# A change to a kernel

A Trainium2 kernel in Tile. Each change is traced through the code before it is run; then its result is given, and at the end why.

## The inputs

From the reference program:

~~~python
D_MODEL = 1024
BATCH = 1
SEQ = 256
DEPTH = 2
N_MIXERS = 2
N_HEADS = 8
HEAD_DIM = D_MODEL // N_HEADS
ATTN_WIDTH = N_HEADS * HEAD_DIM
BLOCK = 256
TOPK_BLOCKS = 3
QUERY_CHUNK = 32
CONV_WIDTH = 3
D_FF = int(math.ceil((8 * D_MODEL / 3) / 256) * 256)
N_ATTN_LAYERS = (DEPTH + 1) // 2
N_CONV_LAYERS = DEPTH // 2
EPS = 1e-6
kernel_name = "hybrid_moba_shortconv_adaln"
_drawn_inputs = setup_inputs
def setup_inputs(seed: int = 0) -> dict:
    key = jax.random.key(seed)
    ks = jax.random.split(key, 16)
    f32 = jnp.float32
    nrm = lambda k, shape, s: (jax.random.normal(k, shape, f32) * s)
    return {
        "x": nrm(ks[0], (BATCH, SEQ, D_MODEL), 1.0),
        "c": nrm(ks[1], (BATCH, D_MODEL), 1.0),
        "w_ada": nrm(ks[2], (DEPTH, D_MODEL, 6 * D_MODEL), 0.5 * D_MODEL ** -0.5),
        "b_ada": nrm(ks[3], (DEPTH, 6 * D_MODEL), 0.02),
        "norm_mix": 1.0 + nrm(ks[4], (DEPTH, D_MODEL), 0.02),
        "norm_ffn": 1.0 + nrm(ks[5], (DEPTH, D_MODEL), 0.02),
        "w_qkv": nrm(ks[6], (N_ATTN_LAYERS, D_MODEL, 3 * ATTN_WIDTH), D_MODEL ** -0.5),
        "w_o": nrm(ks[7], (N_ATTN_LAYERS, ATTN_WIDTH, D_MODEL), ATTN_WIDTH ** -0.5),
        "q_gain": 1.0 + nrm(ks[8], (N_ATTN_LAYERS, HEAD_DIM), 0.02),
        "k_gain": 1.0 + nrm(ks[9], (N_ATTN_LAYERS, HEAD_DIM), 0.02),
        "w_in": nrm(ks[10], (N_CONV_LAYERS, D_MODEL, 3 * D_MODEL), D_MODEL ** -0.5),
        "conv_w": nrm(ks[11], (N_CONV_LAYERS, CONV_WIDTH, D_MODEL), CONV_WIDTH ** -0.5),
        "w_out": nrm(ks[12], (N_CONV_LAYERS, D_MODEL, D_MODEL), D_MODEL ** -0.5),
        "w_gate_up": nrm(ks[13], (DEPTH, D_MODEL, 2 * D_FF), D_MODEL ** -0.5),
        "w_down": nrm(ks[14], (DEPTH, D_FF, D_MODEL), D_FF ** -0.5),
    }
def setup_inputs(seed=0):
    import zlib
    import numpy as np
    out = dict(_drawn_inputs(seed))
    spreads = {}
    factors = {'norm_mix': 4.619, 'norm_ffn': 6.491, 'q_gain': 8.0, 'k_gain': 8.0}
    for name, (base, spread) in spreads.items():
        noise = np.random.default_rng([zlib.crc32(name.encode()), seed]).standard_normal(out[name].shape)
        drawn = base * np.exp(spread * noise) if base else spread * noise
        out[name] = __import__('jax').numpy.asarray(drawn.astype(out[name].dtype))
    for name, factor in factors.items():
        out[name] = (out[name] * factor).astype(out[name].dtype)
    return out
~~~

## The kernel

This version passes the check below.

~~~python
from contextlib import ExitStack
import concourse.bass as bass
import concourse.tile as tile
from concourse import mybir
from concourse._compat import with_exitstack
from concourse.masks import make_identity
F32 = mybir.dt.float32
F32R = mybir.dt.float32r
AF = mybir.ActivationFunctionType
ALU = mybir.AluOpType
AX = mybir.AxisListType
P = 128
S = 256
D = 1024
KD = D // P
H = 8
HD = 128
DEPTH = 2
D_FF = 2816
KF = D_FF // P
CW = 256
EPS = 1e-6
MASKED = -1e30
SH_M, SC_M, G_M, SH_F, SC_F, G_F = range(6)
@with_exitstack
def trunk_kernel(ctx: ExitStack, tc: tile.TileContext, x, c, w_ada, b_ada, norm_mix, norm_ffn, w_qkv, w_o,
                 q_gain, k_gain, w_in, conv_w, w_out, w_gate_up, w_down, out):
    nc = tc.nc
    const = ctx.enter_context(tc.tile_pool(name="const", bufs=1))
    wpool = ctx.enter_context(tc.tile_pool(name="wpool", bufs=1))
    act = ctx.enter_context(tc.tile_pool(name="act", bufs=1))
    tmp = ctx.enter_context(tc.tile_pool(name="tmp", bufs=2))
    psum = ctx.enter_context(tc.tile_pool(name="psum", bufs=1, space=bass.MemoryType.PSUM))
    def ps_gemm(name):
        return psum.tile([P, 2, CW], F32, tag="gemm", name=name, bufs=4)
    def ps_misc(name):
        return psum.tile([P, 512], F32, tag="misc", name=name, bufs=2)
    def ps_alt(name):
        return psum.tile([P, 512], F32, tag="alt", name=name, bufs=2)
    crow = const.tile([KD, P], F32, name="crow")
    nc.sync.dma_start(crow, c[0].rearrange("(j p) -> j p", p=P))
    ident = const.tile([P, P], F32, name="ident")
    make_identity(nc, ident)
    one = const.tile([P, 1], F32, name="one")
    nc.vector.memset(one, 1.0)
    inv_d = const.tile([P, 1], F32, name="inv_d")
    nc.vector.memset(inv_d, 1.0 / D)
    eps = const.tile([P, 1], F32, name="eps")
    nc.vector.memset(eps, EPS)
    causal = const.tile([P, P], F32, name="causal")
    nc.gpsimd.memset(causal, 0.0)
    nc.gpsimd.affine_select(out=causal, in_=causal, pattern=[[-1, P]], compare_op=ALU.is_ge, fill=MASKED, base=0,
                            channel_multiplier=1)
    mask_r = const.tile([P, P], F32R, name="mask_r")
    ident_r = const.tile([P, P], F32R, name="ident_r")
    def columns(rows, n, name):
        dst = const.tile([P, n], F32, name=name)
        ps = ps_misc(name + "_ps")
        nc.tensor.transpose(ps[:, :n], rows[:n], ident[:n, :n])
        nc.vector.tensor_copy(dst, ps[:, :n])
        return dst
    c_ps = ps_misc("c_ps")
    nc.tensor.transpose(c_ps[:, :KD], crow, ident[:KD, :KD])
    sc = const.tile([P, KD], F32, name="sc")
    nc.scalar.activation(sc, c_ps[:, :KD], AF.Silu)
    def load(src, nk, ncol, name):
        wf = wpool.tile([P, 8, CW], F32, tag="wf", name=name, bufs=5)
        flat = wf.rearrange("p k c -> p (k c)")[:, :nk * ncol].rearrange("p (k c) -> p k c", c=ncol)
        nc.sync.dma_start(flat, src.rearrange("(k p) c -> p k c", p=P))
        return flat
    def prep(src, nk, name):
        wf = load(src, nk, CW, "wf_" + name)
        wh = wpool.tile([P, 8, CW], F32R, tag="wh", name="wh_" + name, bufs=3)
        wl = wpool.tile([P, 8, CW], F32R, tag="wl", name="wl_" + name, bufs=3)
        split_w(wf, wh, wl, nk)
        return wh, wl
    def split_w(wf, wh, wl, nk):
        half = nk // 2
        for a, b in ((0, half), (half, nk)):
            nc.scalar.activation(wh[:, a:b], wf[:, a:b], AF.Copy)
            nc.vector.tensor_sub(wl[:, a:b], wf[:, a:b], wh[:, a:b].bitcast(F32))
    mod = const.tile([P, DEPTH * 48], F32, name="mod")
    acc_of = {}
    def ada_piece(l, part, i):
        w = load(w_ada[l, i * 256:(i + 1) * 256, part * D:(part + 1) * D], 2, D, f"wa_{l}_{part}_{i}")
        if i == 0:
            acc_of[l, part] = tmp.tile([P, D], F32, tag="acc", name=f"acc_{l}_{part}")
        acc = acc_of[l, part]
        for kk in range(2):
            k = 2 * i + kk
            if k == 0:
                nc.vector.tensor_scalar(acc, w[:, kk], sc[:, k:k + 1], None, op0=ALU.mult)
            else:
                nc.vector.scalar_tensor_tensor(acc, w[:, kk], sc[:, k:k + 1], acc, op0=ALU.mult, op1=ALU.add)
        if i == 3:
            ps = ps_misc(f"mod_ps_{l}_{part}")
            for j in range(KD):
                nc.tensor.matmul(ps[:, j:j + 1], acc[:, j * P:(j + 1) * P], one, start=True, stop=True)
            col = l * 48 + part * KD
            nc.vector.tensor_add(mod[:, col:col + KD], ps[:, :KD], b_cols[:, col:col + KD])
            if part in (SC_M, SC_F):
                g = v_cols[:, (0 if part == SC_M else 16) + l * KD:][:, :KD]
                nc.vector.scalar_tensor_tensor(mod[:, col:col + KD], mod[:, col:col + KD], 1.0, g,
                                               op0=ALU.add, op1=ALU.mult)
    def mcol(l, part, k):
        i = l * 48 + part * KD + k
        return mod[:, i:i + 1]
    def ada_block(part, b):
        return load(w_ada[0, :, part * D + b * CW:][:, :CW], KD, CW, f"wa0_{part}_{b}")
    first = ada_block(SC_M, 0)
    brow = const.tile([DEPTH * 48, P], F32, name="brow")
    nc.sync.dma_start(brow, b_ada.rearrange("l (j p) -> (l j) p", p=P))
    vrow = const.tile([58, P], F32, name="vrow")
    nc.sync.dma_start(vrow[0:16], norm_mix.rearrange("l (j p) -> (l j) p", p=P))
    nc.sync.dma_start(vrow[16:32], norm_ffn.rearrange("l (j p) -> (l j) p", p=P))
    nc.sync.dma_start(vrow[32:56], conv_w[0].rearrange("w (j p) -> (w j) p", p=P))
    nc.sync.dma_start(vrow[56:57], q_gain)
    nc.sync.dma_start(vrow[57:58], k_gain)
    x_tok = act.tile([P, 2, D], F32, tag="zh", name="x_tok")
    nc.sync.dma_start(x_tok, x[0].rearrange("(t p) d -> p t d", p=P))
    nc.vector.tensor_copy(mask_r, causal)
    nc.vector.tensor_copy(ident_r, ident)
    b_cols = columns(brow, DEPTH * 48, "b_cols")
    v_cols = columns(vrow, 58, "v_cols")
    qg = const.tile([P, 1], F32, name="qg")
    nc.vector.tensor_scalar(qg, v_cols[:, 56:57], HD ** -0.5, None, op0=ALU.mult)
    kg = v_cols[:, 57:58]
    def conv_col(j, k):
        return v_cols[:, 32 + j * KD + k:][:, :1]
    chunks = []
    def add(key, src, nk=KD):
        chunks.append(("w", key, src, nk))
    def ada(l, part):
        return [("a", l, part, i) for i in range(4)]
    def mix(adas, ws):
        done = 0
        for i, w in enumerate(ws):
            chunks.append(w)
            want = (len(adas) * (i + 1)) // len(ws)
            chunks.extend(adas[done:want])
            done = want
    def w(key, src, nk=KD):
        return ("w", key, src, nk)
    qkv = []
    for n, t in ((1, "k"), (2, "v")):
        for j in range(4):
            qkv.append(w((t, j), w_qkv[0][:, n * D + j * CW:][:, :CW]))
    mix(ada(0, G_M) + ada(0, SH_F) + ada(0, SC_F), qkv + [w(("o", j), w_o[0][:, j * CW:][:, :CW]) for j in range(4)])
    def ffn_chunks(l):
        gu, dn = [], []
        for j in range(KF // 2):
            gu.append(w(("g", l, j), w_gate_up[l][:, j * CW:][:, :CW]))
            gu.append(w(("u", l, j), w_gate_up[l][:, D_FF + j * CW:][:, :CW]))
        for j in range(4):
            for i, (a, n) in enumerate(((0, 8), (8, 8), (16, 6))):
                dn.append(w(("d", l, j, i), w_down[l][a * P:(a + n) * P, j * CW:(j + 1) * CW], n))
        return gu, dn
    gu, dn = ffn_chunks(0)
    mix(ada(0, G_F) + ada(1, SH_M) + ada(1, SC_M), gu)
    mix(ada(1, G_M), dn)
    cin = []
    for j in range(4):
        for n, t in ((1, "cg"), (2, "cu"), (0, "cb")):
            cin.append(w((t, j), w_in[0][:, n * D + j * CW:][:, :CW]))
    mix(ada(1, SH_F) + ada(1, SC_F), cin + [w(("co", j), w_out[0][:, j * CW:][:, :CW]) for j in range(4)])
    gu, dn = ffn_chunks(1)
    mix(ada(1, G_F), gu)
    mix([], dn)
    ready = {}
    pos = [0]
    order = [i for i, ch in enumerate(chunks) if ch[0] == "w"]
    place = {chunks[i][1]: n for n, i in enumerate(order)}
    AHEAD = 2
    def produce(upto):
        while pos[0] < len(chunks) and pos[0] <= upto:
            ch = chunks[pos[0]]
            if ch[0] == "a":
                ada_piece(*ch[1:])
            else:
                ready[ch[1]] = prep(ch[2], ch[3], "_".join(map(str, ch[1])))
            pos[0] += 1
    def get(key):
        n = place[key]
        produce(order[min(n + AHEAD, len(order) - 1)])
        return ready.pop(key)
    def mm3(ps, lhs, rhs, first, last):
        (ah, al), (bh, bl) = lhs, rhs
        nc.tensor.matmul(ps, ah, bh, start=first, stop=False, skip_group_check=True)
        nc.tensor.matmul(ps, ah, bl, start=False, stop=False, skip_group_check=True)
        nc.tensor.matmul(ps, al, bh, start=False, stop=last, skip_group_check=True)
    def feat_gemm(parts, xs, nk):
        xh, xl = xs
        for k in range(nk):
            for ps, (wh, wl) in parts:
                for o in range(2):
                    cs = slice(o * P, (o + 1) * P)
                    mm3(ps[:, o], (wh[:, k, cs], wl[:, k, cs]), (xh[:, k], xl[:, k]),
                        k == 0 and o == 0, k == nk - 1)
    def tok_gemm(parts, xs, nk):
        xh, xl = xs
        for k in range(nk):
            for ps, (wh, wl) in parts:
                for t in range(2):
                    ts = slice(t * P, (t + 1) * P)
                    mm3(ps[:, t], (xh[:, k, ts], xl[:, k, ts]), (wh[:, k], wl[:, k]),
                        k == 0 and t == 0, k == nk - 1)
    def new_pair(tag, name, nk):
        return (act.tile([P, nk, S], F32R, tag=tag + "h", name=name + "h"),
                act.tile([P, nk, S], F32R, tag=tag + "l", name=name + "l"))
    xT = act.tile([P, KD, S], F32, name="xT")
    def rstd_rows(r, name):
        ps = ps_misc(name)
        for t in range(2):
            nc.tensor.transpose(ps[:, t * P:(t + 1) * P], r[:, t:t + 1].to_broadcast([P, P]), ident)
        return ps[:, :S]
    def modulated_tile(hs, l, sh, scl, rows, k, name):
        t = tmp.tile([P, S], F32, tag="t", name="t_" + name, bufs=3)
        nc.vector.scalar_tensor_tensor(t, xT[:, k], mcol(l, scl, k), rows, op0=ALU.mult, op1=ALU.mult)
        nc.scalar.activation(hs[0][:, k], t, AF.Identity, bias=mcol(l, sh, k))
        nc.vector.scalar_tensor_tensor(hs[1][:, k], t, mcol(l, sh, k), hs[0][:, k].bitcast(F32),
                                       op0=ALU.add, op1=ALU.subtract)
    def modulated(l, sh, scl, rows, name):
        hs = new_pair("h", name, KD)
        for k in range(KD):
            modulated_tile(hs, l, sh, scl, rows, k, f"{name}_{k}")
        return hs
    class Norm:
        def __init__(self, name):
            self.name, self.n = name, 0
        def take(self, k):
            sq = tmp.tile([P, S], F32, tag="sq", name=f"sq_{self.name}_{k}", bufs=3)
            nc.scalar.activation(sq, xT[:, k], AF.Square)
            if self.n == 0:
                self.sum = sq
            elif self.n < KD - 1:
                s = tmp.tile([P, S], F32, tag="ssum", name=f"ss_{self.name}_{k}")
                nc.gpsimd.tensor_tensor(s, self.sum, sq, op=ALU.add)
                self.sum = s
            else:
                self.last = sq
            self.n += 1
        def rows(self):
            ps = ps_misc("ms_" + self.name)
            for t in range(2):
                ts = slice(t * P, (t + 1) * P)
                nc.tensor.matmul(ps[:, t:t + 1], self.sum[:, ts], inv_d, start=True, stop=False)
                nc.tensor.matmul(ps[:, t:t + 1], self.last[:, ts], inv_d, start=False, stop=True)
            sd = tmp.tile([P, 2], F32, tag="sd", name="sd_" + self.name)
            nc.scalar.activation(sd, ps[:, :2], AF.Sqrt, bias=eps)
            r = tmp.tile([P, 2], F32, tag="rs", name="rs_" + self.name)
            nc.vector.reciprocal(r, sd)
            return rstd_rows(r, "rr_" + self.name)
    def residual(ps, l, gate, k):
        nc.vector.scalar_tensor_tensor(xT[:, k], ps, mcol(l, gate, k), xT[:, k], op0=ALU.mult, op1=ALU.add)
    def out_proj(keys, xs, l, gate, done):
        for j, ks in enumerate(keys):
            pss = [psum.tile([P, S], F32, tag="gemm", name=f"op_{ks[0][0]}_{l}_{j}_{o}", bufs=4) for o in range(2)]
            base = 0
            total = sum(nk for _, nk in ks)
            for key, nk in ks:
                wh, wl = get(key)
                for o in range(2):
                    cs = slice(o * P, (o + 1) * P)
                    for k in range(nk):
                        mm3(pss[o], (wh[:, k, cs], wl[:, k, cs]), (xs[0][:, base + k], xs[1][:, base + k]),
                            base + k == 0, base + k == total - 1)
                base += nk
            for o in range(2):
                residual(pss[o], l, gate, 2 * j + o)
                done(2 * j + o)
    def split(dst, k, src, name, psum_src=False):
        nc.scalar.activation(dst[0][:, k], src, AF.Copy)
        nc.vector.tensor_sub(dst[1][:, k], src, dst[0][:, k].bitcast(F32))
    def ffn(l, rows, done):
        hs = modulated(l, SH_F, SC_F, rows, f"f{l}")
        av = new_pair("a", f"a{l}", KF)
        for j in range(KF // 2):
            pg, pu = ps_gemm(f"pg_{l}_{j}"), ps_gemm(f"pu_{l}_{j}")
            if j == 0:
                feat_gemm([(pg, get(("g", l, j))), (pu, get(("u", l, j)))], hs, KD)
            else:
                feat_gemm([(pg, get(("g", l, j)))], hs, KD)
                feat_gemm([(pu, get(("u", l, j)))], hs, KD)
            s = tmp.tile([P, 2, S], F32, tag="s", name=f"s_{l}_{j}")
            nc.scalar.activation(s, pg, AF.Silu)
            a = tmp.tile([P, 2, S], F32, tag="a", name=f"a_{l}_{j}")
            nc.vector.tensor_mul(a, s, pu)
            split(av, slice(2 * j, 2 * j + 2), a, f"{l}_{j}")
        out_proj([[(("d", l, j, i), n) for i, n in enumerate((8, 8, 6))] for j in range(4)], av, l, G_F, done)
    def mod_block(ps, part, b):
        col = part * KD + 2 * b
        m = mod[:, col:col + 2]
        nc.vector.tensor_add(m, ps, b_cols[:, col:col + 2])
        if part == SC_M:
            nc.vector.scalar_tensor_tensor(m, m, 1.0, v_cols[:, 2 * b:2 * b + 2], op0=ALU.add, op1=ALU.mult)
    def on_vector(part, b, w):
        acc = tmp.tile([P, 2, P], F32, tag="t", name=f"acc_{part}_{b}", bufs=3)
        for k in range(KD):
            for o in range(2):
                wo = w[:, k, o * P:(o + 1) * P]
                if k == 0:
                    nc.vector.tensor_scalar(acc[:, o], wo, sc[:, k:k + 1], None, op0=ALU.mult)
                else:
                    nc.vector.scalar_tensor_tensor(acc[:, o], wo, sc[:, k:k + 1], acc[:, o], op0=ALU.mult, op1=ALU.add)
        ps = ps_misc(f"mod_ps_{part}_{b}")
        for o in range(2):
            nc.tensor.matmul(ps[:, o:o + 1], acc[:, o], one, start=True, stop=True)
        mod_block(ps[:, :2], part, b)
    def on_tensor(part, b, w):
        ps = ps_alt(f"mod_ps_{part}_{b}")
        for k in range(KD):
            nc.tensor.matmul(ps[:, :CW], sc[:, k:k + 1].to_broadcast([P, P]), w[:, k], start=k == 0, stop=k == KD - 1)
        cols = tmp.tile([P, 2], F32, tag="mx", name=f"cols_{part}_{b}")
        for o in range(2):
            diag = tmp.tile([P, P], F32, tag="sqh", name=f"diag_{part}_{b}_{o}")
            nc.vector.scalar_tensor_tensor(diag, ps[:, o * P:(o + 1) * P], 1.0, ident, op0=ALU.mult, op1=ALU.mult,
                                           accum_out=cols[:, o:o + 1])
        mod_block(cols, part, b)
    def x_features(b):
        ps = ps_alt(f"xT_ps_{b}")
        for kk in range(2):
            for t in range(2):
                nc.tensor.transpose(ps[:, kk * S + t * P:][:, :P], x_tok[:, t, (2 * b + kk) * P:][:, :P], ident)
        nc.scalar.activation(xT[:, 2 * b:2 * b + 2], ps.rearrange("p (k s) -> p k s", s=S), AF.Copy)
    hs = new_pair("h", "m0", KD)
    pqs = [ps_gemm(f"pq_{j}") for j in range(4)]
    on_tensor(SC_M, 0, first)
    ssq = const.tile([P, 2], F32, name="ssq0")
    for t in range(2):
        sq = tmp.tile([P, D], F32, tag="acc", name=f"sq0_{t}")
        nc.scalar.activation(sq, x_tok[:, t], AF.Square, accum_out=ssq[:, t:t + 1])
    std = const.tile([P, 2], F32, name="std0")
    nc.scalar.activation(std, ssq, AF.Sqrt, bias=eps, scale=1.0 / D)
    rstd0 = const.tile([P, 2], F32, name="rstd0")
    nc.vector.reciprocal(rstd0, std)
    x_features(0)
    rows0 = rstd_rows(rstd0, "rr_0")
    on_tensor(SH_M, 0, ada_block(SH_M, 0))
    for b in range(4):
        wf = load(w_qkv[0][b * CW:(b + 1) * CW, 0:D], 2, D, f"wf_q_{b}")
        wh = wpool.tile([P, 8, CW], F32R, tag="wh", name=f"wh_q_{b}", bufs=3)
        wl = wpool.tile([P, 8, CW], F32R, tag="wl", name=f"wl_q_{b}", bufs=3)
        for kk in range(2):
            modulated_tile(hs, 0, SH_M, SC_M, rows0, 2 * b + kk, f"m0_{2 * b + kk}")
        split_w(wf.rearrange("p k (j c) -> p (k j) c", c=CW), wh, wl, 8)
        for kk in range(2):
            k = 2 * b + kk
            for j in range(4):
                for t in range(2):
                    ts = slice(t * P, (t + 1) * P)
                    mm3(pqs[j][:, t], (hs[0][:, k, ts], hs[1][:, k, ts]), (wh[:, 4 * kk + j], wl[:, 4 * kk + j]),
                        k == 0 and t == 0, k == KD - 1)
            if kk == 0 and b < 3:
                x_features(b + 1)
                on_vector(SC_M, b + 1, ada_block(SC_M, b + 1))
                on_tensor(SH_M, b + 1, ada_block(SH_M, b + 1))
    qT = act.tile([P, 2, H, S], F32, tag="ah", name="qkT")
    vp = act.tile([P, 2 * D + H * 3 * P], F32, tag="al", name="vp")
    v_sb = vp[:, :2 * D].rearrange("p (t d) -> p t d", d=D)
    probs = vp[:, 2 * D:].rearrange("p (h s) -> p h s", s=3 * P)
    rq = const.tile([P, 4, 2, 2], F32, name="rq")
    def tok_rstd(dst, src, name):
        ss = tmp.tile([P, 4], F32, tag="ss", name="ss_" + name)
        for t in range(2):
            for h in range(2):
                sq = tmp.tile([P, HD], F32, tag="sqh", name=f"sqh_{name}_{t}{h}")
                nc.scalar.activation(sq, src[:, t, h * HD:(h + 1) * HD], AF.Square,
                                     accum_out=ss[:, 2 * t + h:2 * t + h + 1])
        sd = tmp.tile([P, 4], F32, tag="sd4", name="sd_" + name)
        nc.scalar.activation(sd, ss, AF.Sqrt, bias=eps, scale=1.0 / HD)
        nc.vector.reciprocal(dst, sd)
    def to_features(n, j, src):
        name = f"{n}_{j}"
        tk = tmp.tile([P, 2, CW], F32, tag="s", name="tk_" + name)
        if n == 0:
            tok_rstd(rq[:, j].rearrange("p t h -> p (t h)"), src, name)
            nc.scalar.activation(tk, src, AF.Copy)
        else:
            rk = tmp.tile([P, 4], F32, tag="rk", name="rk_" + name)
            tok_rstd(rk, src, name)
            for t in range(2):
                for h in range(2):
                    cs = slice(h * HD, (h + 1) * HD)
                    nc.vector.tensor_scalar(tk[:, t, cs], src[:, t, cs], rk[:, 2 * t + h:2 * t + h + 1], None,
                                            op0=ALU.mult)
        pt = ps_misc("pt_" + name)
        for h in range(2):
            for t in range(2):
                nc.tensor.transpose(pt[:, h * S + t * P:][:, :P], tk[:, t, h * HD:(h + 1) * HD], ident)
        nc.scalar.activation(qT[:, n, 2 * j:2 * j + 2], pt.rearrange("p (h s) -> p h s", s=S), AF.Copy,
                             scale=kg if n else qg)
    def softmax(h):
        q, k = qT[:, 0, h], qT[:, 1, h]
        ps = ps_alt(f"s_{h}")
        nc.tensor.matmul(ps[:, 0:P], q[:, 0:P], k[:, 0:P], start=True, stop=False, skip_group_check=True)
        nc.tensor.matmul(ps[:, P:3 * P], q[:, P:S], k, start=False, stop=False, skip_group_check=True)
        nc.tensor.matmul(ps[:, 0:P], ident_r, mask_r, start=False, stop=True, skip_group_check=True)
        nc.tensor.matmul(ps[:, 2 * P:3 * P], ident_r, mask_r, start=False, stop=True, skip_group_check=True)
        mx = tmp.tile([P, 2], F32, tag="mx", name=f"mx_{h}")
        nb = tmp.tile([P, 2], F32, tag="nb", name=f"nb_{h}")
        sums = tmp.tile([P, 2], F32, tag="sums", name=f"sums_{h}")
        rs = tmp.tile([P, 2], F32, tag="rsm", name=f"rsm_{h}")
        pr = tmp.tile([P, 3 * P], F32, tag="a", name=f"pr_{h}")
        spans = (slice(0, P), slice(P, 3 * P))
        for t, sp in enumerate(spans):
            nc.vector.reduce_max(mx[:, t:t + 1], ps[:, sp], axis=AX.X)
        r = rq[:, h // 2, :, h % 2]
        nc.vector.scalar_tensor_tensor(nb, mx, -1.0, r, op0=ALU.mult, op1=ALU.mult)
        for t, sp in enumerate(spans):
            nc.scalar.activation(pr[:, sp], ps[:, sp], AF.Exp, bias=nb[:, t:t + 1], scale=r[:, t:t + 1],
                                 accum_out=sums[:, t:t + 1])
        nc.vector.reciprocal(rs, sums)
        for t, sp in enumerate(spans):
            nc.vector.tensor_scalar(pr[:, sp], pr[:, sp], rs[:, t:t + 1], None, op0=ALU.mult)
        pt = ps_misc(f"prt_{h}")
        for i in range(3):
            nc.tensor.transpose(pt[:, i * P:(i + 1) * P], pr[:, i * P:(i + 1) * P], ident)
        nc.scalar.activation(probs[:, h], pt[:, :3 * P], AF.Copy)
    for j in range(4):
        to_features(0, j, pqs[j])
    for j in range(4):
        pk = ps_gemm(f"pk_{j}")
        tok_gemm([(pk, get(("k", j)))], hs, KD)
        to_features(1, j, pk)
        for h in (2 * j, 2 * j + 1):
            softmax(h)
    ov = new_pair("z", "ov", H)
    for j in range(4):
        pv = ps_gemm(f"pv_{j}")
        tok_gemm([(pv, get(("v", j)))], hs, KD)
        nc.scalar.activation(v_sb[:, :, j * CW:(j + 1) * CW], pv, AF.Copy)
        for h in (2 * j, 2 * j + 1):
            po = ps_misc(f"po_{h}")
            cs = slice(h * HD, (h + 1) * HD)
            nc.tensor.matmul(po[:, :S], v_sb[:, 0, cs], probs[:, h, :S], start=True, stop=False)
            nc.tensor.matmul(po[:, P:S], v_sb[:, 1, cs], probs[:, h, S:], start=False, stop=True)
            split(ov, h, po[:, :S], f"o{h}")
    n0 = Norm("n0")
    out_proj([[(("o", j), KD)] for j in range(4)], ov, 0, G_M, n0.take)
    n1 = Norm("n1")
    ffn(0, n0.rows(), n1.take)
    hs = modulated(1, SH_M, SC_M, n1.rows(), "m1")
    zv = new_pair("z", "zv", KD)
    ups = [act.tile([P, 2, S + 2], F32, tag=f"up{i}", name=f"up{i}") for i in range(2)]
    for u in ups:
        nc.vector.memset(u[:, :, 0:2], 0.0)
    for j in range(4):
        pc, pu, pb = ps_gemm(f"pc_{j}"), ps_gemm(f"pu_{j}"), ps_gemm(f"pb_{j}")
        wc, wu = get(("cg", j)), get(("cu", j))
        feat_gemm([(pc, wc), (pu, wu)], hs, KD)
        cg = tmp.tile([P, 2, S], F32, tag="s", name=f"cg_{j}")
        nc.scalar.activation(cg, pc, AF.Copy)
        up = ups[j % 2]
        nc.vector.tensor_mul(up[:, :, 2:], cg, pu)
        feat_gemm([(pb, get(("cb", j)))], hs, KD)
        y = tmp.tile([P, 2, S], F32, tag="a", name=f"y_{j}")
        for o in range(2):
            k = 2 * j + o
            nc.scalar.activation(y[:, o], up[:, o, 0:S], AF.Copy, scale=conv_col(0, k))
            for i in (1, 2):
                nc.vector.scalar_tensor_tensor(y[:, o], up[:, o, i:i + S], conv_col(i, k), y[:, o],
                                               op0=ALU.mult, op1=ALU.add)
        z = tmp.tile([P, 2, S], F32, tag="s", name=f"z_{j}")
        nc.vector.tensor_mul(z, y, pb)
        split(zv, slice(2 * j, 2 * j + 2), z, f"z{j}")
    n2 = Norm("n2")
    out_proj([[(("co", j), KD)] for j in range(4)], zv, 1, G_M, n2.take)
    of = out[0].rearrange("(t p) d -> p t d", p=P)
    o_sb = {}
    def store(k):
        ps = ps_misc(f"out_ps_{k}")
        for t in range(2):
            nc.tensor.transpose(ps[:, t * P:(t + 1) * P], xT[:, k, t * P:(t + 1) * P], ident)
        j, o = divmod(k, 2)
        if o == 0:
            o_sb[j] = tmp.tile([P, 2, 2 * P], F32, tag="s", name=f"osb_{j}")
        nc.scalar.activation(o_sb[j][:, :, o * P:(o + 1) * P], ps[:, :S].rearrange("p (t f) -> p t f", t=2), AF.Copy)
        if j == 3:
            nc.sync.dma_start(of[:, :, k * P:(k + 1) * P], o_sb[j][:, :, o * P:(o + 1) * P])
        elif o == 1:
            nc.sync.dma_start(of[:, :, j * 2 * P:(j + 1) * 2 * P], o_sb[j])
    ffn(1, n2.rows(), store)
_INS = ["x", "c", "w_ada", "b_ada", "norm_mix", "norm_ffn", "w_qkv", "w_o", "q_gain", "k_gain", "w_in", "conv_w",
        "w_out", "w_gate_up", "w_down"]
_OUTS = [((1, S, D), "float32")]
def kernel(**inputs):
    import numpy as _np
    import concourse.bacc as _bacc
    import concourse.tile as _tile
    from concourse import mybir as _mybir
    from concourse.bass_utils import run_bass_kernel_spmd as _run
    nc = _bacc.Bacc("TRN2", target_bir_lowering=False, num_devices=1)
    arrays, args = {}, []
    for name in _INS:
        a = _np.ascontiguousarray(inputs[name])
        arrays[f"in_{name}_dram"] = a
        args.append(nc.dram_tensor(f"in_{name}_dram", a.shape, _mybir.dt.from_np(a.dtype), kind="ExternalInput").ap())
    for i, (shape, dtype) in enumerate(_OUTS):
        dt = _mybir.dt.from_np(_np.dtype(dtype))
        args.append(nc.dram_tensor(f"out_{i}_dram", shape, dt, kind="ExternalOutput").ap())
    with _tile.TileContext(nc) as tc:
        trunk_kernel(tc, *args)
    r = _run(nc, [arrays], core_ids=[0])
    return r.results[0]["out_0_dram"]
~~~

## The check

Each version is built for the chip and then run in the instruction-level simulator with its race detector on. The run must end, and the outputs must be finite and agree with the reference within bounds. A version can fail by a data race, a semaphore race, a deadlock, NaN or inf, wrong values, a read of memory that it has not written, or a refusal by the build. The simulator fills memory that was never written with NaN and refuses most reads of bytes that still belong to an earlier tile. Tile gives a tile its slot at its first write; tiles of one tag take their slots in the order in which the code first writes them, while other ready work may be reordered; a deadlock over slots is found when the kernel is built. The race detector takes semaphore waits and drains, with what follows from them, as order. Queue order serves between TensorE's matmuls and transposes, except in the row-tile case below; on another engine it does not order a compute instruction's write after an earlier compute instruction's read, whatever the distance. It also counts as data races, when nothing orders them, two engines on one PSUM bank and 32-partition quadrant, reads included; two matmuls from different row tiles of one tiling mode into one bank and quadrant; and two Pool instructions in which different Q7 cores both read or both write the same 16 partitions, the cores being counted from each operand's start partition. A wait on an engine's compute instruction covers its earlier compute instructions. Most reads of SBUF or PSUM bytes last written under another tensor's name are refused, padding included.

## Change 1, to the kernel above

~~~diff
--- before.py
+++ after.py
@@ -35,6 +35,8 @@
         return psum.tile([P, 2, CW], F32, tag="gemm", name=name, bufs=4)
     def ps_misc(name):
         return psum.tile([P, 512], F32, tag="misc", name=name, bufs=2)
+    def ps_alt2(name):
+        return psum.tile([P, 2, CW], F32, tag="alt", name=name, bufs=2)
     def ps_alt(name):
         return psum.tile([P, 512], F32, tag="alt", name=name, bufs=2)
     crow = const.tile([KD, P], F32, name="crow")
@@ -116,7 +118,8 @@
     nc.sync.dma_start(vrow[32:56], conv_w[0].rearrange("w (j p) -> (w j) p", p=P))
     nc.sync.dma_start(vrow[56:57], q_gain)
     nc.sync.dma_start(vrow[57:58], k_gain)
-    x_tok = act.tile([P, 2, D], F32, tag="zh", name="x_tok")
+    x_flat = act.tile([P, KD * (S + 2)], F32, tag="zh", name="x_tok")
+    x_tok = x_flat[:, :2 * D].rearrange("p (t d) -> p t d", d=D)
     nc.sync.dma_start(x_tok, x[0].rearrange("(t p) d -> p t d", p=P))
     nc.vector.tensor_copy(mask_r, causal)
     nc.vector.tensor_copy(ident_r, ident)
@@ -145,7 +148,8 @@
     for n, t in ((1, "k"), (2, "v")):
         for j in range(4):
             qkv.append(w((t, j), w_qkv[0][:, n * D + j * CW:][:, :CW]))
-    mix(ada(0, G_M) + ada(0, SH_F) + ada(0, SC_F), qkv + [w(("o", j), w_o[0][:, j * CW:][:, :CW]) for j in range(4)])
+    mix(ada(0, G_M) + ada(0, SC_F), qkv)
+    mix(ada(0, SH_F), [w(("o", j), w_o[0][:, j * CW:][:, :CW]) for j in range(4)])
     def ffn_chunks(l):
         gu, dn = [], []
         for j in range(KF // 2):
@@ -162,7 +166,8 @@
     for j in range(4):
         for n, t in ((1, "cg"), (2, "cu"), (0, "cb")):
             cin.append(w((t, j), w_in[0][:, n * D + j * CW:][:, :CW]))
-    mix(ada(1, SH_F) + ada(1, SC_F), cin + [w(("co", j), w_out[0][:, j * CW:][:, :CW]) for j in range(4)])
+    mix(ada(1, SC_F), cin)
+    mix(ada(1, SH_F), [w(("co", j), w_out[0][:, j * CW:][:, :CW]) for j in range(4)])
     gu, dn = ffn_chunks(1)
     mix(ada(1, G_F), gu)
     mix([], dn)
@@ -207,6 +212,14 @@
     def new_pair(tag, name, nk):
         return (act.tile([P, nk, S], F32R, tag=tag + "h", name=name + "h"),
                 act.tile([P, nk, S], F32R, tag=tag + "l", name=name + "l"))
+    RAW = KD * (S + 2)
+    def wide_pair(name):
+        flat = [act.tile([P, RAW], F32R, tag="z" + p, name=name + p) for p in "hl"]
+        return (tuple(f[:, :KD * S].rearrange("p (k s) -> p k s", s=S) for f in flat),
+                tuple(f.rearrange("p (k s) -> p k s", s=S + 2) for f in flat))
+    def raw_in(pair):
+        flat = [t.rearrange("p k s -> p (k s)") for t in pair]
+        return tuple(f[:, KF * S - RAW:].rearrange("p (k s) -> p k s", s=S + 2) for f in flat)
     xT = act.tile([P, KD, S], F32, name="xT")
     def rstd_rows(r, name):
         ps = ps_misc(name)
@@ -225,8 +238,8 @@
             modulated_tile(hs, l, sh, scl, rows, k, f"{name}_{k}")
         return hs
     class Norm:
-        def __init__(self, name):
-            self.name, self.n = name, 0
+        def __init__(self, name, l, sh, scl, raw):
+            self.name, self.n, self.l, self.sh, self.scl, self.raw = name, 0, l, sh, scl, raw
         def take(self, k):
             sq = tmp.tile([P, S], F32, tag="sq", name=f"sq_{self.name}_{k}", bufs=3)
             nc.scalar.activation(sq, xT[:, k], AF.Square)
@@ -239,6 +252,16 @@
             else:
                 self.last = sq
             self.n += 1
+            rh, rl = self.raw
+            a = mcol(self.l, self.scl, k)
+            nc.scalar.activation(rh[:, k, :S], xT[:, k], AF.Copy, scale=a)
+            nc.vector.scalar_tensor_tensor(rl[:, k, :S], xT[:, k], a, rh[:, k, :S].bitcast(F32), op0=ALU.mult,
+                                           op1=ALU.subtract)
+            if k == KD - 1:
+                i = self.l * 48 + self.sh * KD
+                sh = mod[:, i:i + KD].unsqueeze(2).to_broadcast([P, KD, 2])
+                nc.scalar.activation(rh[:, :, S:], sh, AF.Copy)
+                nc.vector.tensor_sub(rl[:, :, S:], sh, rh[:, :, S:].bitcast(F32))
         def rows(self):
             ps = ps_misc("ms_" + self.name)
             for t in range(2):
@@ -249,7 +272,9 @@
             nc.scalar.activation(sd, ps[:, :2], AF.Sqrt, bias=eps)
             r = tmp.tile([P, 2], F32, tag="rs", name="rs_" + self.name)
             nc.vector.reciprocal(r, sd)
-            return rstd_rows(r, "rr_" + self.name)
+            rows = tmp.tile([P, S], F32, tag="rrow", name="rrow_" + self.name, bufs=1)
+            nc.scalar.activation(rows, rstd_rows(r, "rr_" + self.name), AF.Copy)
+            return rows
     def residual(ps, l, gate, k):
         nc.vector.scalar_tensor_tensor(xT[:, k], ps, mcol(l, gate, k), xT[:, k], op0=ALU.mult, op1=ALU.add)
     def out_proj(keys, xs, l, gate, done):
@@ -271,20 +296,43 @@
     def split(dst, k, src, name, psum_src=False):
         nc.scalar.activation(dst[0][:, k], src, AF.Copy)
         nc.vector.tensor_sub(dst[1][:, k], src, dst[0][:, k].bitcast(F32))
-    def ffn(l, rows, done):
+    def raw_gemm(keys, raw, rows, name):
+        pss = [[psum.tile([P, S + 2], F32, tag="gemm", name=f"raw_{name}_{i}{o}", bufs=4) for o in range(2)]
+               for i in range(2)]
+        ws = [get(k) for k in keys]
+        for k in range(KD):
+            for ps, (wh, wl) in zip(pss, ws):
+                for o in range(2):
+                    cs = slice(o * P, (o + 1) * P)
+                    mm3(ps[o], (wh[:, k, cs], wl[:, k, cs]), (raw[0][:, k], raw[1][:, k]), k == 0, k == KD - 1)
+        res = []
+        for i, tag in enumerate("sa"):
+            y = tmp.tile([P, 2, S], F32, tag=tag, name=f"rawy_{name}_{i}")
+            b = tmp.tile([P, 2], F32, tag="rawb", name=f"rawb_{name}_{i}")
+            for o in range(2):
+                nc.vector.tensor_copy(b[:, o:o + 1], pss[i][o][:, S:S + 1])
+                nc.vector.tensor_mul(y[:, o], pss[i][o][:, :S], rows)
+            res.append((y, b))
+        return res
+    def ffn(l, norm, av, done):
+        rows = norm.rows()
         hs = modulated(l, SH_F, SC_F, rows, f"f{l}")
-        av = new_pair("a", f"a{l}", KF)
         for j in range(KF // 2):
-            pg, pu = ps_gemm(f"pg_{l}_{j}"), ps_gemm(f"pu_{l}_{j}")
             if j == 0:
-                feat_gemm([(pg, get(("g", l, j))), (pu, get(("u", l, j)))], hs, KD)
+                (s, bs), (a, ba) = raw_gemm([("g", l, j), ("u", l, j)], norm.raw, rows, f"f{l}")
+                for o in range(2):
+                    nc.scalar.activation(s[:, o], s[:, o], AF.Silu, bias=bs[:, o:o + 1])
+                    nc.vector.scalar_tensor_tensor(a[:, o], a[:, o], ba[:, o:o + 1], s[:, o], op0=ALU.add,
+                                                   op1=ALU.mult)
             else:
+                new = ps_alt2 if j == 1 else ps_gemm
+                pg, pu = new(f"pg_{l}_{j}"), new(f"pu_{l}_{j}")
                 feat_gemm([(pg, get(("g", l, j)))], hs, KD)
                 feat_gemm([(pu, get(("u", l, j)))], hs, KD)
-            s = tmp.tile([P, 2, S], F32, tag="s", name=f"s_{l}_{j}")
-            nc.scalar.activation(s, pg, AF.Silu)
-            a = tmp.tile([P, 2, S], F32, tag="a", name=f"a_{l}_{j}")
-            nc.vector.tensor_mul(a, s, pu)
+                s = tmp.tile([P, 2, S], F32, tag="s", name=f"s_{l}_{j}")
+                nc.scalar.activation(s, pg, AF.Silu)
+                a = tmp.tile([P, 2, S], F32, tag="a", name=f"a_{l}_{j}")
+                nc.vector.tensor_mul(a, s, pu)
             split(av, slice(2 * j, 2 * j + 2), a, f"{l}_{j}")
         out_proj([[(("d", l, j, i), n) for i, n in enumerate((8, 8, 6))] for j in range(4)], av, l, G_F, done)
     def mod_block(ps, part, b):
@@ -424,7 +472,7 @@
         to_features(1, j, pk)
         for h in (2 * j, 2 * j + 1):
             softmax(h)
-    ov = new_pair("z", "ov", H)
+    ov, _ = wide_pair("ov")
     for j in range(4):
         pv = ps_gemm(f"pv_{j}")
         tok_gemm([(pv, get(("v", j)))], hs, KD)
@@ -435,23 +483,33 @@
             nc.tensor.matmul(po[:, :S], v_sb[:, 0, cs], probs[:, h, :S], start=True, stop=False)
             nc.tensor.matmul(po[:, P:S], v_sb[:, 1, cs], probs[:, h, S:], start=False, stop=True)
             split(ov, h, po[:, :S], f"o{h}")
-    n0 = Norm("n0")
+    av = new_pair("a", "a0", KF)
+    n0 = Norm("n0", 0, SH_F, SC_F, raw_in(av))
     out_proj([[(("o", j), KD)] for j in range(4)], ov, 0, G_M, n0.take)
-    n1 = Norm("n1")
-    ffn(0, n0.rows(), n1.take)
-    hs = modulated(1, SH_M, SC_M, n1.rows(), "m1")
-    zv = new_pair("z", "zv", KD)
+    zv, zraw = wide_pair("zv")
+    n1 = Norm("n1", 1, SH_M, SC_M, zraw)
+    ffn(0, n0, av, n1.take)
+    rows = n1.rows()
+    hs = modulated(1, SH_M, SC_M, rows, "m1")
     ups = [act.tile([P, 2, S + 2], F32, tag=f"up{i}", name=f"up{i}") for i in range(2)]
     for u in ups:
         nc.vector.memset(u[:, :, 0:2], 0.0)
     for j in range(4):
-        pc, pu, pb = ps_gemm(f"pc_{j}"), ps_gemm(f"pu_{j}"), ps_gemm(f"pb_{j}")
-        wc, wu = get(("cg", j)), get(("cu", j))
-        feat_gemm([(pc, wc), (pu, wu)], hs, KD)
-        cg = tmp.tile([P, 2, S], F32, tag="s", name=f"cg_{j}")
-        nc.scalar.activation(cg, pc, AF.Copy)
         up = ups[j % 2]
-        nc.vector.tensor_mul(up[:, :, 2:], cg, pu)
+        if j == 0:
+            (cg, bc), (cu, bu) = raw_gemm([("cg", j), ("cu", j)], zraw, rows, "m1")
+            for o in range(2):
+                nc.scalar.activation(cg[:, o], cg[:, o], AF.Identity, bias=bc[:, o:o + 1])
+                nc.vector.scalar_tensor_tensor(up[:, o, 2:], cu[:, o], bu[:, o:o + 1], cg[:, o], op0=ALU.add,
+                                               op1=ALU.mult)
+        else:
+            pc, pu = ps_gemm(f"pc_{j}"), ps_gemm(f"pu_{j}")
+            feat_gemm([(pc, get(("cg", j)))], hs, KD)
+            feat_gemm([(pu, get(("cu", j)))], hs, KD)
+            cg = tmp.tile([P, 2, S], F32, tag="s", name=f"cg_{j}")
+            nc.scalar.activation(cg, pc, AF.Copy)
+            nc.vector.tensor_mul(up[:, :, 2:], cg, pu)
+        pb = ps_alt2(f"pb_{j}")
         feat_gemm([(pb, get(("cb", j)))], hs, KD)
         y = tmp.tile([P, 2, S], F32, tag="a", name=f"y_{j}")
         for o in range(2):
@@ -463,7 +521,8 @@
         z = tmp.tile([P, 2, S], F32, tag="s", name=f"z_{j}")
         nc.vector.tensor_mul(z, y, pb)
         split(zv, slice(2 * j, 2 * j + 2), z, f"z{j}")
-    n2 = Norm("n2")
+    av = new_pair("a", "a1", KF)
+    n2 = Norm("n2", 1, SH_F, SC_F, raw_in(av))
     out_proj([[(("co", j), KD)] for j in range(4)], zv, 1, G_M, n2.take)
     of = out[0].rearrange("(t p) d -> p t d", p=P)
     o_sb = {}
@@ -479,7 +538,7 @@
             nc.sync.dma_start(of[:, :, k * P:(k + 1) * P], o_sb[j][:, :, o * P:(o + 1) * P])
         elif o == 1:
             nc.sync.dma_start(of[:, :, j * 2 * P:(j + 1) * 2 * P], o_sb[j])
-    ffn(1, n2.rows(), store)
+    ffn(1, n2, av, store)
 _INS = ["x", "c", "w_ada", "b_ada", "norm_mix", "norm_ffn", "w_qkv", "w_o", "q_gain", "k_gain", "w_in", "conv_w",
         "w_out", "w_gate_up", "w_down"]
 _OUTS = [((1, S, D), "float32")]
~~~

### Trace

**Step 1. The hunks in order.**
- `ps_alt2`: a `[P, 2, CW]` tile in tag `alt`, still 2 bufs.
- `x_flat`: tag `zh`, 2064 columns; `x_tok` becomes a view of the first 2048.
- Two `mix` regroupings: `ada(·, SC_F)` moves ahead, `ada(·, SH_F)` goes among the `o`/`co` chunks.
- `wide_pair` (tags `zh`/`zl`, 2064 columns) and `raw_in` (the tail of an `ah`/`al` tile).
- `Norm`: takes `l, sh, scl, raw`; `take` also writes a raw pair; `rows` copies into the SBUF tile `rrow` (bufs 1).
- `raw_gemm`: four `gemm` tiles `[P, 258]`, tags `s`, `a`, `rawb`.
- `ffn`: j=0 uses `raw_gemm`, j=1 uses `alt`; `av` comes from the caller.
- Main body: `ov`/`zv` by `wide_pair`; conv j=0 raw; `pb` in `alt`; `av` made before each `out_proj`.

**Step 2. PSUM budget and groups.** Tags `gemm` 4, `misc` 2, `alt` 2 make 8 banks, as before. `[P, 2, CW]` is 2048 bytes, one bank. A raw tile is 258·4 = 1032 bytes, padded to one bank, so each raw accumulation group has its own bank. `mm3(ps[o], ..., k == 0, k == KD - 1)` starts at k=0 for every tile, and nothing else opens a group there. For `pg` in `alt2`, `feat_gemm` starts only at `k == 0 and o == 0`; the o=1 half finds its bits cleared and overwrites, which is the idiom of the Trainium skill's PSUM page for groups sharing a bank on disjoint columns. N = 258 is below 512.

**Step 3. Space.** Per partition, with 32-byte padding.
- `const`: seven tiles of 512 = 3584; `mod` and `b_cols` 768; `v_cols` 256; eight small tiles 256; `rq` 64. Sum 4928.
- `wpool`: 5·8192 + 6·8192 = 90112.
- `act`: `zh`, `zl` 2·8256 = 16512; `xT` 8192; `h` pair 16384; `ah`, `al` 2·22528 = 45056; `up0`, `up1` 2·2080 = 4160. Sum 90304.
- `tmp`: `acc` 8192, `t` 3072, `sq` 3072, `ssum` 2048, `s` 4096, `a` 4096, `sqh` 1024, `rrow` 1024; ten small tags at 64 = 640. Sum 27264.

The total is 212608. The Trainium skill's SBUF page gives about 208 KiB usable. That leaves a few hundred bytes: it fits, narrowly, if padding is 32 bytes and the limit is that figure.

**Step 4. Is `mod` written before `take` reads it?** `n0.take(0)` reads `mcol(0, SC_F, 0)`. `ada(0, G_M) + ada(0, SC_F)` is 8 pieces over 8 `qkv` chunks, one after each, so all precede `("o", 0)`. `SH_F` pieces follow o0, o1, o2, o3. `get(("o", 2))` produces up to order place +2, which is `("g", 0, 0)`, beyond the last `SH_F` piece. `take(7)` comes after `get(("o", 3))`, so the shift columns are traced as written earlier.

For `n2` the same holds: `SC_F` ends within `cin`, and `get(("co", 2))` reaches `("g", 1, 0)`. For `n1`, `SH_M` and `SC_M` of layer 1 lie in the layer-0 `gu` mix, all produced before its down projection. No stale `mod`.

**Step 5. The raw region inside `av`.** `KF * S - RAW` = 5632 − 2064 = 3568, so raw holds columns 3568..5631. The j=0 `split` writes 0..511, clear of it. j=6 writes 3072..3583, the first overlap, traced after `raw_gemm` has read everything; Tile records the write-after-read on the same tile. By j=10 columns 5120..5631 are rewritten, so the down projection reads only new values. The first write of `a0` is in `n0.take(0)`; `qT` and `vp` in those slots have their last readers in the softmax and `po` loops, before `out_proj`. `a1` likewise follows the layer-0 down projection.

**Step 6. The raw region inside `zv`.** `zraw` has pitch 258 over all 2064 columns. `n1.take(k)` writes `[:, k, :S]`, and k=7 writes `[:, :, S:]`, so every column that a matmul reads is written under the same tile name. Conv j=0 reads it in `raw_gemm`; the j=0 `split` overwrites columns 0..511 afterwards. `ov`'s last reads precede `n1`. Columns 2048..2063 of `ov` and `x_flat` are never read.

**Step 7. Arithmetic.** Raw column s is W^T(a·x), column S is W^T(sh). `tensor_mul(y, pss, rows)` gives W^T(a·x)·rstd, since rstd depends only on the token, and the copied bias is column S. Silu then applies `bias=bs`, and `(a + ba) * s` is the gated product. In conv, `Identity` with `bc`, then `(cu + bu) * cg` goes into `up[:, o, 2:]`. Both equal the modulated forms. The hi/lo split keeps the residual `x*a - rh`, so precision is of the same kind as before.

**Step 8. Operands.** `tensor_mul(y[:, o], pss[i][o][:, :S], rows)` would break the rule of one PSUM tensor input if `rows` stayed in PSUM; the `rrow` copy puts it in SBUF. The Copy activation takes a `[P, 1]` scale, which ScalarE allows. The shift broadcast `[P, 8, 2]` has a zero step in a free dimension, with partitions in dim 0. Raw starts of 258k and 3568 elements are element-aligned. Whether the builder adds a float32r rule on 258 columns, the Trainium skill does not say; the count is even.

**Step 9. Can slots deadlock?** `ws = [get(k) for k in keys]` creates g0, u0, g1, then u1, with 3 `wh` slots. u1's split awaits g0's release; g0's matmuls need raw, which needs `SH_F` pieces earlier in every tag than u1. No edge returns to u1, and other ready work may go ahead. The four `gemm` tiles await `op_2` and `op_3`, freed by `residual`, which does not need the raw tiles. Releasing the raw tiles needs `rows`, which takes `misc` tiles traced before them. `rrow` with one buffer is rewritten by `n1.rows()` only after the layer-0 readers. `rawb`, `s` and `a` each take tiles in code order, with at most two live. Nothing circular appears.

**Step 10. Ordering across engines.** The new ScalarE write of `rh`, the VectorE read of it and the TensorE reads are all accesses to Tile tiles, so Tile supplies the waits. The bias copy and the product are both VectorE reads of a finished bank. GpSimd gains no instruction.

**Step 11. Forecast.** No fault was found. The riskiest new access is the raw pair in the tail of `av`, closed by j=0 being the sole reader before the j=6 write. The remaining doubt is the narrow margin and the builder's treatment of the broadcast and of 258-column float32r operands. A pass is expected.

Verdict before the run: it passes the check (chance of passing: 82 in 100).

### Result

The version passed the check.

## Why change 1 passed

A near version read memory that it had not written, or went out of bounds:

~~~text
RuntimeError: Attempt to read data for sbuf tensor mod_94 (id: 15) accessed memory that's uninitialized
~~~

From that version to this one:

~~~diff
--- before.py
+++ after.py
@@ -149,5 +149,6 @@
         for j in range(4):
             qkv.append(w((t, j), w_qkv[0][:, n * D + j * CW:][:, :CW]))
-    mix(ada(0, G_M) + ada(0, SH_F) + ada(0, SC_F), qkv + [w(("o", j), w_o[0][:, j * CW:][:, :CW]) for j in range(4)])
+    mix(ada(0, G_M) + ada(0, SC_F), qkv)
+    mix(ada(0, SH_F), [w(("o", j), w_o[0][:, j * CW:][:, :CW]) for j in range(4)])
     def ffn_chunks(l):
         gu, dn = [], []
@@ -166,5 +167,6 @@
         for n, t in ((1, "cg"), (2, "cu"), (0, "cb")):
             cin.append(w((t, j), w_in[0][:, n * D + j * CW:][:, :CW]))
-    mix(ada(1, SH_F) + ada(1, SC_F), cin + [w(("co", j), w_out[0][:, j * CW:][:, :CW]) for j in range(4)])
+    mix(ada(1, SC_F), cin)
+    mix(ada(1, SH_F), [w(("co", j), w_out[0][:, j * CW:][:, :CW]) for j in range(4)])
     gu, dn = ffn_chunks(1)
     mix(ada(1, G_F), gu)
@@ -256,5 +258,5 @@
             nc.vector.scalar_tensor_tensor(rl[:, k, :S], xT[:, k], a, rh[:, k, :S].bitcast(F32), op0=ALU.mult,
                                            op1=ALU.subtract)
-            if k == 0:
+            if k == KD - 1:
                 i = self.l * 48 + self.sh * KD
                 sh = mod[:, i:i + KD].unsqueeze(2).to_broadcast([P, KD, 2])
~~~

The weak place is `mod`. `take` now reads `mcol(self.l, self.scl, k)` during `out_proj`, but `ada_piece` writes a part's columns only at `i == 3`, and `get` produces chunks only up to two weight chunks ahead (`AHEAD = 2`). A read traced before the write finds unwritten bytes: the code gives the order, and the message shows that the read is refused.

In the near version 12 pieces followed 12 chunks. `get(("o", 0))` stops at `("o", 2)`, so 10 pieces are out and `SC_F` has two of its four. `n0.take(0)` reads `SC_F` unwritten. That is the likely read; the message names `mod_94` but no part or layer. Layer 1 had the same gap: by `("co", 2)`, 7 of 8 pieces.

Here `mix(ada(0, G_M) + ada(0, SC_F), qkv)` finishes `SC_F` before `("o", 0)`, and `mix(ada(1, SC_F), cin)` before `("co", 0)`. `SH_F` now trails the `o` and `co` chunks, its last piece after the fourth, so the shift read could not stay at `k == 0`; it moved to `k == KD - 1`. By then `get(("o", 2))` has passed that piece on its way to `("g", 0, 0)`. The kernel before the change was safe because `modulated` first read these parts after `out_proj`.

The trace in hindsight. The forecast was right. Step 4 decided it: its counts of pieces against chunks and its look-ahead to `("g", 0, 0)` recount correctly.

Step 9 is false in "creates g0, u0, g1, then u1". `get(("o", 2))` and `get(("o", 3))` had already produced g0 and u0, so of these four `raw_gemm` produces only g1 and u1.

The sum of 212608 bytes recounts; it leaves out whatever `make_identity` may allocate, which is not printed. The pass settles the doubts on space, on the broadcast and on the 258-column float32r operands for the build and simulator; a chip was not run.

To carry over. When a read of lazily produced data moves into an earlier callback, count which pieces the look-ahead has emitted at the first call, including the piece that does the final write.
